# A change to a kernel

A Trainium2 kernel in raw Bass. Each change is traced through the code before it is run; then its result is given, and at the end why.

## The inputs

From the reference program:

~~~python
D_MODEL = 1024
BATCH = 1
SEQ = 256
DEPTH = 2
RET_HEADS = 4
RET_QK_DIM = 128
RET_V_DIM = 256
RET_CHUNK = 128
SB_HEADS = 8
SB_HEAD_DIM = 128
SB_BLOCK = 128
D_FF = 4 * D_MODEL
ROPE_BASE = 10000.0
NORM_EPS = 1e-6
GN_EPS = 1e-5
RET_QK = RET_HEADS * RET_QK_DIM
RET_V = RET_HEADS * RET_V_DIM
SB_W = SB_HEADS * SB_HEAD_DIM
IN_SIZES = (RET_QK, RET_QK, RET_V, RET_V, SB_W, SB_W, SB_W, D_MODEL, D_MODEL)
D_IN = RET_QK * 2 + RET_V * 2 + SB_W * 3 + D_MODEL * 2
DEPTH_2 = 1
D_MIX = D_MODEL
POOL_WINDOWS = (2, 4, 8, 16)
POOL_GROUPS = len(POOL_WINDOWS)
POOL_CH = 64
POOL_WIDTH = POOL_GROUPS * POOL_CH
MAX_WIN = max(POOL_WINDOWS)
HGRN_WIDTH = D_MIX - POOL_WIDTH
HGRN_HEAD_DIM = 128
HGRN_HEADS = HGRN_WIDTH // HGRN_HEAD_DIM
CHUNK = 64
D_FF_2 = 4 * D_MODEL
RMS_EPS = 1e-5
IN_WIDTH = POOL_WIDTH + 4 * HGRN_WIDTH
_drawn_inputs = setup_inputs
def setup_inputs(seed=0):
    out = dict(first_inputs(seed))
    for name, value in second_inputs(seed + 1).items():
        if name != "x":
            out[name + "_2"] = value
    return out
def setup_inputs(seed=0):
    import zlib
    import numpy as np
    out = dict(_drawn_inputs(seed))
    spreads = {}
    factors = {'hgrn_norm_g_2': 2.67}
    for name, (base, spread) in spreads.items():
        noise = np.random.default_rng([zlib.crc32(name.encode()), seed]).standard_normal(out[name].shape)
        drawn = base * np.exp(spread * noise) if base else spread * noise
        out[name] = __import__('jax').numpy.asarray(drawn.astype(out[name].dtype))
    for name, factor in factors.items():
        out[name] = (out[name] * factor).astype(out[name].dtype)
    return out
~~~

## The kernel

This version passes the check below. Parts that the changes do not touch are left out, as marked.

~~~python
import math
from contextlib import ExitStack
import numpy as np
import concourse.bass as bass
from concourse import mybir
F32 = mybir.dt.float32
F32R = mybir.dt.float32r
U32 = mybir.dt.uint32
U8 = mybir.dt.uint8
ALU = mybir.AluOpType
ACT = mybir.ActivationFunctionType
X_AXIS = mybir.AxisListType.X
P = 128
D = 1024
T = 256
TILES = T // P
KT = D // P
DEPTH = 2
HALF = 512
RET_H, SB_H, HG_H = 4, 8, 6
# ... lines 21 to 31 left out
GATE_FLOOR = -40.0
NEVER = -1e9
NORM_EPS, RMS_EPS, GN_EPS = 1e-6, 1e-5, 1e-5
SLOTS = 4
# ... lines 36 to 38 left out
FF_PAIRS = MLP_PIECES // 2
MIX_USES, MLP_USES, MIX2_USES = 36, FF_PAIRS, 12
# ... lines 41 to 46 stand in the diff
        self.terms = tuple(t for t in terms if not isinstance(t[0], int))
    def __add__(self, n):
        return Place(self.fixed + n, *self.terms)
    def slot(self, n):
        assert all(stride % n == 0 for _, stride in self.terms)
        return self.fixed % n
    def count(self, more=0, per=1):
        v = self.fixed // per + more
        for reg, stride in self.terms:
            v = reg * (stride // per) + v
        return v
def constants():
# ... lines 59 to 71 left out
    before = (s < t).astype(f)
# ... lines 73 to 75 left out
    square = np.stack([np.eye(P, dtype=f), np.full((P, P), 1.0 / T, f), later, np.ones((P, P), f)], 1)
# ... lines 77 to 86 left out
def build(nc, x, w_in, p_ret, p_sb, w_out, w_up, w_down, g_mix, g_mlp, g_final, norm_mix_g_2, w_in_2, pool_w_2,
# ... lines 88 to 90 left out
    with ctx:
# ... lines 92 to 95 left out
        at = [0]
        def place(name, shape, dtype, offset=None):
            size = int(np.prod(shape[1:])) * mybir.dt.size(dtype)
            if offset is None:
                offset = at[0]
                at[0] += -(-size // 32) * 32
            assert base + offset + size <= slab_base(nc, 0), name
            return nc.alloc_sbuf_tensor_at(name, shape, dtype, offset=base + offset)
# ... lines 104 to 117 left out
        gain_row = place("gain_row", [P, D], F32, gain_row_at)
        ones_row = place("ones_row", [P, P], F32, gain_row_at + D * 4)
# ... lines 120 to 132 left out
        sq_r = place("sq_r", [P, 4, P], F32R, at[0])
        sq_c = place("sq_c", [P, 4, P], F32)
        ident, mean_w = (sq_c[:, i, :] for i in (0, 1))
        later, ones = sq_r[:, 2, :], sq_r[:, 3, :]
        rope_c = place("rope_c", [P, 2, T], F32)
        levels_c = place("levels_c", [P, TILES, MASKS], F32)
        hcol = place("hcol", [P, 8, HG_H], F32)
        pool_w = place("pool_w", [P, 2, P], F32)
        at[0] = -(-at[0] // ROW) * ROW
        mix_c_at = at[0]
        decay_c = place("decay_c", [P, RET_H, CAUSAL], F32)
        mask_c = place("mask_c", [P, CAUSAL], F32)
        at[0] = -(-at[0] // ROW) * ROW
        sb_at = at[0]
# ... lines 147 to 149 left out
        ret_at = at[0]
        retqkv = place("retqkv", [P, RET_H, 4, T], F32)
        retT = place("retT", [P, RET_H * 2, 2 * T], F32R, ret_at)
        u_at = at[0]
# ... lines 154 to 158 left out
        logw_at = at[0]
        logw = place("logw", [P, 2, CAUSAL], F32)
        var_hi, var_lo = (place(f"var_{n}", [P, T], F32R, at[0] + i * T * 4) for i, n in enumerate(("hi", "lo")))
        wts = place("wts", [P, 2, CAUSAL], F32)
        rs = place("rs", [P, CAUSAL], F32)
        y_at = at[0]
        ry = place("ry", [P, 2, 2, T], F32)
        rest_hi = place("rest_hi", [P, 2, CAUSAL], F32R, at[0])
        rest_lo = place("rest_lo", [P, 2, CAUSAL], F32R, htok_at)
        rsq = place("rsq", [P, 2, T], F32)
        rrstd = place("rrstd", [P, T], F32)
        mean_r = place("mean_r", [P, P], F32R)[:, :]
        gtmp = (place("gtmp", [P, 2, T], F32), place("gtmp_odd", [P, 2, T], F32, logw_at))
        squares_at += 2 * 2 * T * 4
        squares = place("squares", [P, D], F32, squares_at)
        uT = place("uT", [P, 3, 2, 2 * T], F32R, u_at)
        us = place("us", [P, 2, T], F32, y_at)
        junk = place("junk", [P, 2, HALF], F32, y_at)
# ... lines 177 to 180 left out
        at[0] = mix_c_at
        hz = place("hz", [P, TILES, HG_H, P], F32)
        ho = place("ho", [P, HG_H, T], F32, mix_c_at)
        he_at = at[0]
        he = place("he", [P, TILES, HG_H, P], F32)
        hg = place("hg", [P, HG_H, T], F32, he_at)
        hk_at = at[0]
        hk = place("hk", [P, TILES, HG_H, P], F32)
        o_scale = place("o_scale", [P, HG_H, T], F32, hk_at)
        yT_at = at[0]
        k_ring = place("k_ring", [P, K_RING, TILES, HG_H, P], F32)
        yT = place("yT", [P, KT, 2 * T], F32R, yT_at)
# ... lines 193 to 195 left out
        k_cross = place("k_cross", [P, HG_H, P], F32)
        hq = place("hq", [P, TILES, HG_H, P], F32, htok_at + 2 * T * 4)
# ... lines 198 to 209 stand in the diff
        ps = ctx.enter_context(nc.psum_tensor("ps", [P, 8, HALF], F32))
        def sem(name):
            return ctx.enter_context(nc.semaphore(name))
        raw_in = [sem(f"raw_in{i}") for i in range(SLOTS)]
        hi_ready = sem("hi_ready")
        lo_ready = sem("lo_ready")
        piece_used = sem("piece_used")
        pair_act = sem("pair_act")
        pair_free = sem("pair_free")
        consts_in, decay_in, masks_in = sem("consts_in"), sem("decay_in"), sem("masks_in")
# ... lines 220 to 229 stand in the diff
        rstd_ready, root_log, wide_bias, wide_log, wide_root = (
            sem(n) for n in ("rstd_ready", "root_log", "wide_bias", "wide_log", "wide_root"))
# ... lines 232 to 252 left out
        consts2_in, cols_in, pads_zero, pool_w_zero, pool_w_in = (
            sem(n) for n in ("consts2_in", "cols_in", "pads_zero", "pool_w_zero", "pool_w_in"))
        lb_step, pool_step, pool_full, pool_hi = (
# ... lines 256 to 263 stand in the diff
            sem(n) for n in ("o_full", "o_copied", "o_squared", "o_mean", "o_log", "o_rstd", "o_normed", "o_gated",
                             "o_hi", "y_lo"))
# ... lines 266 to 310 left out
        def ring_piece(k):
            assert k != 1
            return Place(DEPTH * LAYER_PIECES + k - (k > 1))
# ... lines 314 to 320 left out
        DIAGS = HG_H // 2
# ... lines 322 to 364 left out
        def _(sp):
            def piece_in(piece, source):
                sp.wait_ge(piece_used, piece.count(1))
                s = piece.slot(SLOTS)
                d = raw[:, s, :].rearrange("p (k c) -> p k c", k=source.shape[1])
                sp.dma_start(d, source).then_inc(raw_in[s], 16)
            def gain_load(n, source, read=None):
                sp.wait_ge(*(read or (h_ready, n.count(1) * 4)))
                sp.dma_start(gain[:, n.slot(2), :], source.partition_broadcast(P)).then_inc(gain_in[n.slot(2)], 16)
# ... lines 374 to 393 left out
            def x_load(t):
                sp.dma_start(xs[:, t, :], xt[t]).then_inc(x_in[t], 16)
            def second_block_ahead():
# ... lines 397 to 405 stand in the diff
                    piece = Place(k, (L, LAYER_PIECES))
                    column = {"rq": 0, "rk": 512, "rv": 1024, "rg": 2048, "sbq": 3072, "sbk": 4096, "sbv": 5120,
                              "ga": 6144, "gb": 7168}.get(kind)
                    if kind in ("sbv", "rv"):
                        source = along(w_in[L], 4 * (i % 2), column + HALF * (i // 2))
                    elif column is not None:
                        source = across(w_in[L], column + 256 * i)
                    elif kind == "wout":
                        source = along(w_out[L], 4 * (i // 2), HALF * (i % 2))
                    else:
                        source = across({"pret": p_ret, "psb": p_sb}[kind][L], 256 * i)
                    if k == 0 and L == 0:
                        d = raw[:, 0, :].rearrange("p (k c) -> p k c", k=4)
                        sp.wait_ge(piece_used, 1)
                        sp.dma_start(d[:, 0:2, :], source[:, 0:2, :]).then_inc(first_half, 16)
                        sp.dma_start(d[:, 2:4, :], source[:, 2:4, :]).then_inc(raw_in[0], 16)
# ... lines 422 to 425 left out
                    if k == 3 and L == 0:
                        sp.dma_start(sq_c[:, 1:4, :], square[:, 1:4]).then_inc(masks_in, 16)
                        sp.dma_start(mask_c[:, :], mask).then_inc(masks_in, 16)
# ... lines 429 to 432 left out
                    if k == 10 and L == 0:
                        sp.dma_start(rope_c[:, :, :], rope).then_inc(consts_in, 16)
                    if k == 14 and L == 0:
                        sp.dma_start(decay_c[:, :, :], decay).then_inc(decay_in, 16)
                    if k == 12 and L == 1:
                        sp.dma_start(levels_c[:, :, :], levels).then_inc(cols_in, 16)
                        for row, part, n in ((LB_LOGIT, hgrn_lb_logits_2, HG_H), (HNORM, hgrn_norm_g_2, HG_H),
                                             (PSCALE, pool_scale_2, 2)):
                            sp.dma_start(hcol[:, row, 0:n], part[0].rearrange("(h p) -> p h", p=P),
                                         allow_slow_non_contiguous=True).then_inc(cols_in, 16)
                    if k == 16 and L == 1:
                        sp.wait_ge(pool_w_zero, 1)
                        for g in range(len(WINDOWS)):
                            lo = 64 * (g % 2)
                            sp.dma_start(pool_w[lo:lo + 64, g // 2, lo:lo + 64], pool_w_2[0, g]).then_inc(pool_w_in, 16)
# ... lines 448 to 478 left out
        def _(pe):
            def mm(o, lhsT, rhs, start, stop):
                return pe.matmul(o, lhsT, rhs, start=start, stop=stop)
# ... lines 482 to 539 left out
            def lo_products(piece, use):
# ... lines 541 to 550 left out
                last.then_inc(*((aside_used, 1) if piece is ASIDE else (piece_used, 1)))
# ... lines 552 to 568 left out
            def down(piece, i, first, slot):
# ... lines 570 to 572 left out
                last.then_inc(piece_used, 1)
            def mlp(n, stage, piece, use, then=None):
# ... lines 575 to 585 left out
                for t in range(TILES):
                    for j, slot in enumerate((1, 0, 2)):
# ... lines 588 to 596 left out
                        if t == 1:
                            last.then_inc(piece_used, 1)
            def out_products(piece, i, t, moving):
# ... lines 600 to 605 stand in the diff
            def out_piece(piece, i, moving=hT):
                for t in range(TILES):
                    last = out_products(piece, i, t, moving)
                last.then_inc(piece_used, 1)
            def out_by_token(n, piece, moving=hT):
                out_products(piece, 2, 0, moving).then_inc(out_full, 1)
                out_products(piece + 1, 3, 0, moving).then_inc(out_full, 1)
                turn_tile(n, 0, 0)
                out_products(piece, 2, 1, moving).then_inc(piece_used, 1)
                turn_tile(n, 0, 1)
                out_products(piece + 1, 3, 1, moving).then_inc(piece_used, 1)
# ... lines 617 to 629 stand in the diff
                if not L:
                    turn_tile(mixer_norm, 0, 0)
                    turn_tile(mixer_norm, 0, 1)
                    mm(ps[:, 1, 0:P], pool_w[:, 0, :], pool_w[:, 0, :], True, True)
                def stage(name, i):
                    pair, head = Place(i, (L, SB_H // 2)), Place(i, (L, RET_H))
                    if name == "sb_scores":
                        pe.wait_ge(pair_free, use_of("sbk", i, L).count(3))
# ... lines 638 to 652 left out
                    elif name == "sb_out":
                        pe.wait_ge(weight_exp, pair.count(1))
                        pe.wait_ge(pair_free, use_of("sbv", 2 * (i // 2), L).count(3))
# ... lines 656 to 667 left out
                    elif name == "ret_out":
# ... lines 669 to 671 left out
                        pe.wait_ge(pair_free, use_of("rv", 2 * (i // 2), L).count(3))
# ... lines 673 to 677 left out
                    elif name == "ret_var":
# ... lines 679 to 683 left out
                        mm(ps[:, 7, 0:T], mean_r, var_lo[:, :], False, True).then_inc(ret_var, 1)
# ... lines 685 to 756 left out
            def joined(piece, use, between):
# ... lines 758 to 768 left out
                last.then_inc(piece_used, 1)
            def pairs(kind, i):
# ... lines 771 to 779 left out
                elif kind == "level":
# ... lines 781 to 786 left out
                    pe.wait_ge(q_ready, DIAGS + i)
# ... lines 788 to 792 left out
                elif kind == "cross":
                    o = ps[:, pair_bank(CROSS):pair_bank(CROSS) + 2, :].rearrange("p b c -> p (b c)")
                    pe.wait_ge(placed_act, CROSS - MASKED - 1)
                    pe.wait_ge(q_ready, DIAGS + CROSS)
# ... lines 797 to 801 left out
            def slot(n):
                for kind, i in PAIR_SLOTS.get(n, ()):
                    if kind == "out":
                        pe.wait_ge(placed_act, CROSS - MASKED + 1)
                        for r in range(DIAGS):
                            for j in range(2):
                                h = 2 * r + j
                                o, c = ps[:, 4 + r, j * T:(j + 1) * T], slice(h * P, (h + 1) * P)
                                mm(o[:, 0:P], hv[:, 0, c], st[:, 0, h, :], True, True)
                                mm(o[:, P:T], hv[:, 0, c], cross[:, h, :], True, False)
                                last = mm(o[:, P:T], hv[:, 1, c], st[:, 1, h, :], False, True)
                            last.then_inc(o_full, 1)
                    elif kind == "mean":
                        pe.wait_ge(pool_step, 9)
                        pe.wait_ge(pool_w_in, 16 * len(WINDOWS))
                        for b in range(2):
                            last = mm(ps[:, 7, b * T:(b + 1) * T], pool_w[:, b, :], pmix[:, b, :], True, True)
# ... lines 819 to 826 stand in the diff
                kind, i = mixer2_piece(k)
                piece, use = k != 1 and ring_piece(k), Place(use0 + mixer2_use(k))
                if kind == "v":
                    hi, lo = split_ready(piece)
                    if i != 1:
                        pe.wait_ge(pair_free, use.count(1))
                    rows, width = (range(4 * i, 4 * i + 4), HALF) if i < 2 else (range(KT), 256)
                    for t in range(TILES):
                        if t == 1:
                            slot(2 * k)
                        for n, kk in enumerate(rows):
                            w = slice(n * width, (n + 1) * width)
                            last = three(ps[:, 2 * use.slot(2) + t, 0:width], hT[:, kk, :], t, hi[:, w], lo[:, w],
                                         kk == 0, kk == KT - 1)
# ... lines 841 to 850 stand in the diff
                slot(2 * k + 1)
            mlp(Place(5), ((1, DEPTH * FF_PAIRS),), ring_piece(MIX2_PIECES), Place(use0 + MIX2_USES))
        @block.scalar
        def _(act):
            def convert(piece):
                s = piece.slot(SLOTS)
                act.wait_ge(raw_in[s], piece.count(1, SLOTS) * 16)
                for half in HALVES:
                    act.activation(w_hi[:, s, half], raw[:, s, half], ACT.Copy).then_inc(hi_ready, 1)
            def carry_cross(piece, use):
                if piece is ASIDE:
                    act.wait_ge(aside_used, 1)
                else:
                    act.wait_ge(piece_used, piece.count(SLOTS + 1))
                b = 2 * use.slot(2)
                act.activation(carry[:, use.slot(2), :, :], ps[:, b:b + 2, T:2 * T], ACT.Copy).then_inc(pair_act, 1)
            def square_sum(n, m, t, c):
                act.wait_ge(x_ready, n.count(0) * 4 + (2 * t + c + 1))
# ... lines 869 to 871 left out
                act.activation(junk[:, c, :], xs[:, t, half], ACT.Square, scale=D ** -0.5,
                               accum_out=sumsq[:, 2 * t + c:2 * t + c + 1]).then_inc(sq_ready, 1)
            def inverse_root(n, t, bias):
                c = slice(t, t + 1)
                act.activation(rstd[:, c], sumsq[:, 2 * t + 1:2 * t + 2], ACT.Ln, bias=bias).then_inc(root_log, 1)
                act.wait_ge(root_log, 2 * n + t + 1)
                act.activation(rstd[:, c], rstd[:, c], ACT.Exp, scale=-0.5).then_inc(rstd_ready, 1)
            def norm_root(n, m, t):
                act.wait_ge(sq_ready, m.count(0) * 4 + 2 * (t + 1))
# ... lines 881 to 887 stand in the diff
                               accum_out=sumsq[:, 2 * t + 1:2 * t + 2]).then_inc(sq_ready, 2)
                act.wait_ge(sq_ready, 2 * (t + 1))
                inverse_root(0, t, norm_eps[:, 0:1])
            def turned_hi(h, t, c, step=1):
                act.wait_ge(h_turned, h.count(0) * 4 + (2 * t + c + 1))
                act.activation(hT[:, 4 * c:4 * c + 4, t * P:(t + 1) * P],
                               ps[:, token_bank(t, c), :].rearrange("p (k c) -> p k c", c=P)[:, :, ::step],
                               ACT.Copy).then_inc(h_hi, 1)
            def mlp(n, h, stage, piece, use, more, aside=False):
# ... lines 897 to 899 left out
                for t in range(TILES):
                    act.wait_ge(x_ready, n.count(1) * 4)
# ... lines 902 to 916 left out
                if aside:
                    act.wait_ge(aside_in, 16)
                    act.activation(aside_hi[:, HALVES[0]], aside_raw[:, HALVES[0]], ACT.Copy)
                    act.activation(aside_hi[:, HALVES[1]], aside_raw[:, HALVES[1]], ACT.Copy).then_inc(aside_hi_ready, 1)
                carry_cross(piece + 27, use + 14)
                convert(piece + 30)
                convert(piece + 31)
# ... lines 924 to 929 stand in the diff
                mixer_norm, here = Place(0, (L, 2)), Place(0, (L, LAYER_PIECES))
# ... lines 931 to 940 left out
                else:
                    first_root(0)
                    act.wait_ge(first_half, 16)
                    act.activation(w_hi[:, 0, HALVES[0]], raw[:, 0, HALVES[0]], ACT.Copy).then_inc(hi_ready, 1)
                    turned_hi(mixer_norm, 0, 0)
                    act.wait_ge(raw_in[0], 16)
                    act.activation(w_hi[:, 0, HALVES[1]], raw[:, 0, HALVES[1]], ACT.Copy).then_inc(hi_ready, 1)
# ... lines 948 to 953 left out
                def stage(name, i):
# ... lines 955 to 960 left out
                    elif name == "sb_rest":
                        act.wait_ge(neg_log_rest, pair.count(1))
                        act.activation(rest_hi[:, :, :], zs[:, :, :], ACT.Copy).then_inc(rest_rounded, 1)
# ... lines 964 to 966 left out
                    elif name == "sb_out":
                        act.wait_ge(sb_out, pair.count(1))
                        act.activation(sbT[:, 2 * i:2 * i + 2, 0:T],
                                       ps[:, 6, :].rearrange("p (j t) -> p j t", j=2), ACT.Copy).then_inc(sb_hi, 1)
                    elif name == "ret_out":
                        act.wait_ge(ret_out, head.count(1))
                        act.activation(rsq[:, :, :], ps[:, 5, :].rearrange("p (e t) -> p e t", e=2),
                                       ACT.Square).then_inc(ret_squared, 1)
                    elif name == "ret_var":
# ... lines 976 to 978 left out
                        act.activation(rrstd[:, :], rrstd[:, :], ACT.Exp, scale=-0.5).then_inc(ret_rstd, 1)
# ... lines 980 to 1028 left out
            def wide_inverse(t):
# ... lines 1030 to 1035 left out
                act.activation(v, v, ACT.Exp, scale=-0.5).then_inc(wide_root, 1)
# ... lines 1037 to 1054 left out
            for t in range(TILES):
                act.wait_ge(rstd_ready, 2 * 2 + (t + 1))
                act.activation(xs[:, t, :], wide[:, t, :], ACT.Copy, scale=rstd[:, t:t + 1]).then_inc(x_ready, 2)
            def taken(piece, use, o, width=T):
                act.wait_ge(piece_used, piece.count(SLOTS + 1))
                b = 2 * use.slot(2)
                act.activation(o, ps[:, b:b + 2, 0:width], ACT.Copy).then_inc(pair_act, 1)
            def taken_by_tile(piece, use, o):
                act.wait_ge(piece_used, piece.count(SLOTS + 1))
                b = 2 * use.slot(2)
                act.activation(o, ps[:, b:b + 2, 0:T].rearrange("p h (t c) -> p h t c", t=TILES),
                               ACT.Copy).then_inc(pair_act, 1)
            def taken_in_order(piece, use, o):
                act.wait_ge(piece_used, piece.count(SLOTS + 1))
                b = 2 * use.slot(2)
                act.activation(o[:, :, 0:P], ps[:, b:b + 2, 0:P], ACT.Copy)
                act.activation(o[:, :, P:T], ps[:, b:b + 2, P:T][:, :, ::-1], ACT.Copy).then_inc(pair_act, 1)
            def forget(i):
                z, e = hz[:, :, 2 * i:2 * i + 2, :], he[:, :, 2 * i:2 * i + 2, :]
                act.wait_ge(f_clamped, i + 1)
                act.activation(e, z, ACT.Exp, scale=-1.0).then_inc(f_exp, 1)
# ... lines 1076 to 1078 left out
                act.activation(z, z, ACT.Exp, scale=-1.0).then_inc(f_sig, 1)
            def forget_bound(i):
                act.wait_ge(f_k, 2 * (i + 1))
                for h in (2 * i, 2 * i + 1):
                    act.activation(hz[:, :, h, :], hz[:, :, h, :], ACT.Identity, scale=hcol[:, ONE_LESS, h:h + 1],
                                   bias=hcol[:, LB, h:h + 1]).then_inc(f_done, 1)
            def silu(n):
                act.wait_ge(silu_clamped, n + 1)
                act.activation(htmp[:, :, :], htmp[:, :, :], ACT.Exp, scale=-1.0).then_inc(silu_exp, 1)
                act.wait_ge(silu_exp, n + 1)
# ... lines 1089 to 1098 stand in the diff
                else:
                    act.wait_ge(k_even, n)
                    act.wait_ge(k_odd, n)
                if n >= K_RING and n < CROSS - 1:
                    act.wait_ge(pairs_full, DIAGS + n - K_RING + 1)
                m = LEVELS[n]
                if n == CROSS - 1:
                    act.activation(k_cross[:, :, m:P], k_level(n)[:, 1, :, m:P], ACT.Copy).then_inc(k_odd, 1)
# ... lines 1107 to 1110 left out
            def put(n):
                act.wait_ge(pairs_full, DIAGS + n)
                o = ps[:, pair_bank(n):pair_bank(n) + 2, :].rearrange("p b c -> p (b c)")[:, 0:HG_H * P]
                if n == CROSS:
                    act.activation(cross[:, :, :], o.rearrange("p (h c) -> p h c", c=P), ACT.Copy).then_inc(placed_act, 1)
                    return
                if n == MASKED:
                    act.wait_ge(placed_dve, DIAGS + MASKED - 1)
# ... lines 1119 to 1125 left out
            def scale_rows(r):
                act.wait_ge(o_mean, r + 1)
                v = o_scale[:, 2 * r:2 * r + 2, :]
                act.activation(v, ps[:, 4 + r, :].rearrange("p (h t) -> p h t", h=2), ACT.Ln, scale=T / P,
                               bias=rms_eps[:, 0:1]).then_inc(o_log, 1)
                act.wait_ge(o_log, r + 1)
                act.activation(v, v, ACT.Exp, scale=-0.5).then_inc(o_rstd, 1)
            def round_rows(r):
                act.wait_ge(o_gated, r + 1)
                act.activation(yT[:, 2 + 2 * r:4 + 2 * r, 0:T], o_square[:, 2 * r:2 * r + 2, :], ACT.Copy).then_inc(o_hi, 1)
            for k in range(MIX2_PIECES):
                kind, i = mixer2_piece(k)
                piece, use = ASIDE if k == 1 else ring_piece(k), Place(use0 + mixer2_use(k))
                h2 = slice(2 * i, 2 * i + 2)
# ... lines 1140 to 1145 left out
                    put(6)
                if k == 11:
# ... lines 1148 to 1154 stand in the diff
                    taken_by_tile(piece, use, by_head(hz, i))
                elif kind == "q":
                    taken_by_tile(piece, use, by_head(hq, i))
                elif kind == "pool":
                    taken_in_order(piece, use, pads[:, 0, :, PAD:])
# ... lines 1160 to 1167 stand in the diff
                    forget(i)
                    if i:
                        forget_bound(i - 1)
                    if i == 2:
                        forget_bound(2)
# ... lines 1173 to 1192 stand in the diff
                    carry_keys(3)
                if k == 8:
# ... lines 1195 to 1198 left out
            mlp(Place(6), Place(5), Place(2), ring_piece(MIX2_PIECES), Place(use0 + MIX2_USES), False)
# ... lines 1200 to 1205 left out
            act.activation(htok[:, 1, HALF:D], htok[:, 1, HALF:D], ACT.Copy, scale=rstd[:, 1:2]).then_inc(last_row, 1)
        @block.gpsimd
        def _(pool):
# ... lines 1209 to 1213 left out
            def mlp(stage, eps):
                for t in range(TILES):
                    c = slice(t, t + 1)
# ... lines 1217 to 1220 left out
            pool.memset(pool_w[:, :, :], 0.0).then_inc(pool_w_zero, 1)
            pool.memset(powers[:, 0:1], -0.5).then_inc(small_set, 1)
            pool.memset(powers[:, 1:2], -1.0).then_inc(small_set, 1)
            pool.memset(rms_eps[:, :], RMS_EPS).then_inc(small_set, 1)
# ... lines 1225 to 1231 stand in the diff
            pool.sem_inc(h_ready, 8)
            pool.sem_inc(gain_in[0], 16)
            pool.sem_inc(row_gained, 4)
            pool.sem_inc(mean_ready, 2)
            for L in range(DEPTH):
                if L:
                    means(Place(L), NORM_EPS)
                else:
                    for t in range(TILES):
                        pool.wait_ge(x_in[t], 16)
                        pool.sem_inc(x_ready, 2)
                for k in range(MIX_PIECES):
                    kind, i = mixer_piece(k)
                    if k == 20 and L == 1:
                        lbs = [hcol[:, r, :] for r in (LB_LOGIT, LB_EXP, LB, ONE_LESS)]
                        pool.wait_ge(cols_in, 64)
                        pool.tensor_tensor(lbs[1], lbs[0], lbs[0], ALU.subtract).then_inc(lb_step, 1)
                        pool.wait_ge(lb_step, 3)
                        pool.tensor_tensor(hcol[:, LB_P, :], lbs[1], hcol[:, LB_INV, :], ALU.mult).then_inc(lb_step, 1)
                        pool.wait_ge(lb_step, 4)
                        pool.tensor_tensor(lbs[2], hcol[:, LB_P, :], hcol[:, LB_P, :], ALU.subtract).then_inc(lb_step, 1)
# ... lines 1253 to 1295 left out
            pool.memset(pads[:, :, :, 0:PAD], 0.0).then_inc(pads_zero, 1)
            mlp(Place(2), norm_eps[:, 1:2])
# ... lines 1298 to 1303 stand in the diff
                    half = HALVES[n]
                    dve.wait_ge(hi_ready, piece.count(0) * 2 + (n + 1))
# ... lines 1306 to 1309 left out
            def split_lo(o, hi, value):
                return dve.tensor_tensor(o, value, hi.bitcast(F32), ALU.subtract)
            def add_cross(use, o):
                dve.wait_ge(pair_act, use.count(1))
                b = 2 * use.slot(2)
                dve.tensor_tensor(o, ps[:, b:b + 2, 0:T], carry[:, use.slot(2), :, :], ALU.add).then_inc(pair_free, 1)
            def quarter(t, c):
                return slice(c * HALF, (c + 1) * HALF)
            def gained(n, h, m, t, c):
                q = quarter(t, c)
                dve.wait_ge(x_ready, n.count(0) * 4 + (2 * t + c + 1))
# ... lines 1321 to 1332 left out
            def down_sum(n, h, stage, piece, t, c):
# ... lines 1334 to 1336 left out
                if (t, c) == (1, 1):
                    dve.wait_ge(piece_used, (piece + 31).count(SLOTS + 1))
                else:
                    dve.wait_ge(down_full, h.count(0, 2) * 3 + (2 * t + c + 1))
                dve.scalar_tensor_tensor(out=xs[:, t, q], in0=ps[:, 4 + 2 * t + c, :], scalar=row_scale[:, t:t + 1],
                                         in1=xs[:, t, q], op0=ALU.mult, op1=ALU.add).then_inc(x_ready, 1)
            def mlp(n, h, stage, piece, use, more, aside=False, late=False):
                def out_row(t, c):
# ... lines 1345 to 1347 left out
                    else:
                        dve.wait_ge(piece_used, (piece + (c - 2)).count(SLOTS + 1))
                    dve.tensor_tensor(xs[:, t, q], ps[:, 4 + 2 * t + c, :], xs[:, t, q], ALU.add).then_inc(x_ready, 1)
                    dve.wait_ge(x_ready, n.count(0) * 4 + (2 * t + c + 1))
# ... lines 1352 to 1637 left out
            def forget_in(i, use):
                z = hz[:, :, 2 * i:2 * i + 2, :]
                if i < 2:
                    dve.wait_ge(pair_act, use.count(1))
                    b = 2 * use.slot(2)
                    dve.tensor_tensor(by_head(hz, i), ps[:, b:b + 2, 0:T].rearrange("p h (t c) -> p h t c", t=TILES),
                                      carry[:, use.slot(2), :, :].rearrange("p h (t c) -> p h t c", t=TILES),
                                      ALU.add).then_inc(pair_free, 1)
                    dve.wait_ge(pair_free, use.count(3))
                else:
                    dve.wait_ge(pair_act, use.count(1))
                    dve.sem_inc(pair_free, 1)
                dve.tensor_scalar(z, z, GATE_FLOOR, None, ALU.max).then_inc(f_clamped, 1)
# ... lines 1651 to 1657 left out
            def span(n):
                if n == 1:
                    dve.wait_ge(f_done, HG_H)
# ... lines 1661 to 1665 left out
            def next_keys(n):
                if n == 0:
                    dve.wait_ge(f_k, HG_H)
                    dve.wait_ge(f_done, HG_H)
# ... lines 1670 to 1673 left out
                if n >= K_RING and n < CROSS - 1:
                    dve.wait_ge(pairs_full, DIAGS + n - K_RING + 1)
                m = LEVELS[n]
                if n == CROSS - 1:
                    dve.tensor_tensor(k_cross[:, :, 0:m], k_level(n)[:, 0, :, 0:m],
                                      spans[n][:, 0, :, 1:2].to_broadcast([P, HG_H, m]), ALU.mult).then_inc(k_even, 1)
# ... lines 1680 to 1683 left out
            def beside(v):
                t = htmp[:, :, :]
                return t if len(v.shape) == 3 else t.rearrange("p a (b c) -> p a b c", b=2)
            def silu_in(n, v, use):
                dve.wait_ge(pair_act, use.count(1))
                dve.sem_inc(pair_free, 1)
# ... lines 1690 to 1695 stand in the diff
                    dve.tensor_tensor(silu_queries(n), twos(hq, n), htmp[:, :, :].rearrange("p a (b two) -> p a b two", two=2),
                                      ALU.mult).then_inc(silu_done, 1)
                else:
                    dve.tensor_tensor(v, v, beside(v), ALU.mult).then_inc(silu_done, 1)
            def twos(tile, i):
                return strided(tile, 2 * i * P, (ROW_HEADS, TILES), (2, P), (1, 2))
            def silu_queries(i):
                return strided(hq3, 2 * i * TRIPLE, (HG_H * TRIPLE, TILES), (3, P), (1, 2))
            def third_of(i, row):
                return strided(hq3, 2 * i * TRIPLE + 2, (row, TILES), (3, P), (1, 1))
            def first_query(i):
                dve.wait_ge(silu_done, i + 1)
# ... lines 1708 to 1713 left out
            def next_query(n):
                dve.wait_ge(q_ready, DIAGS + n)
                if n:
                    dve.wait_ge(pairs_full, DIAGS + n)
# ... lines 1718 to 1726 left out
            def put_diagonal(r):
                dve.wait_ge(pairs_full, r + 1)
                if r == 0:
                    dve.wait_ge(cols_in, 64)
# ... lines 1731 to 1744 left out
            def put(n):
                m = LEVELS[n]
                dve.wait_ge(pairs_full, DIAGS + n)
                dve.wait_ge(placed_dve, DIAGS + n - 1)
# ... lines 1749 to 1775 left out
            def normed(r):
                v = ho[:, 2 * r:2 * r + 2, :]
                dve.wait_ge(o_rstd, r + 1)
                dve.wait_ge(o_copied, r + 1)
                dve.tensor_tensor(v, v, o_scale[:, 2 * r:2 * r + 2, :], ALU.mult).then_inc(o_normed, 1)
# ... lines 1781 to 1787 stand in the diff
                                  ALU.mult).then_inc(o_gated, 1)
            def gated_lo(r):
                v = o_square[:, 2 * r:2 * r + 2, :]
                dve.wait_ge(o_hi, r + 1)
                split_lo(yT[:, 2 + 2 * r:4 + 2 * r, T:2 * T], yT[:, 2 + 2 * r:4 + 2 * r, 0:T], v).then_inc(y_lo, 1)
            for k in range(MIX2_PIECES):
                kind, i = mixer2_piece(k)
                use = Place(use0 + mixer2_use(k))
                h2 = slice(2 * i, 2 * i + 2)
# ... lines 1797 to 1815 left out
                if k == 11:
                    for r in range(DIAGS):
# ... lines 1818 to 1827 stand in the diff
                if kind == "v":
                    next_query(2 * i + 1)
# ... lines 1830 to 1836 stand in the diff
                    keys(0)
                    keys(1)
# ... lines 1839 to 1842 left out
                if kind == "q":
                    silu_out(i, hq[:, :, h2, :])
# ... lines 1845 to 1856 left out
                    next_keys(4)
                if k == 9:
# ... lines 1859 to 1877 stand in the diff
                    gated(2)
                    gated_lo(2)
            dve.wait_ge(x_ready, 4 * 6)
            mlp(Place(6), Place(5), Place(2), ring_piece(MIX2_PIECES), Place(use0 + MIX2_USES), False, late=True)
            last_mlp = (Place(6), Place(5), Place(2), ring_piece(MIX2_PIECES))
# ... lines 1883 to 1903 left out
~~~

## The check

Each version is built for the chip and then run in the instruction-level simulator with its race detector on. The run must end, and the outputs must be finite and agree with the reference within bounds. A version can fail by a data race, a semaphore race, a deadlock, NaN or inf, wrong values, a read of memory that it has not written, or a refusal by the build. The simulator fills memory that was never written with NaN and refuses most reads of bytes that still belong to an earlier tile.

## Change 1, to the kernel above

~~~diff
--- before.py
+++ after.py
@@ -41,6 +41,7 @@
 LAYER_USES = MIX_USES + MLP_USES
 ALL_PIECES = DEPTH * LAYER_PIECES + MIX2_PIECES - 1 + MLP_PIECES
 ASIDE = "f1"
+ROW_AT = 96
 class Place:
     def __init__(self, fixed, *terms):
         self.fixed = fixed + sum(reg * stride for reg, stride in terms if isinstance(reg, int))
@@ -198,12 +199,14 @@
         hq3_at = at[0]
         hq3 = place("hq3", [P, TILES, HG_H, TRIPLE], F32)
         o_square = place("o_square", [P, HG_H, T], F32, hq3_at)
+        o_sq_hi = place("o_sq_hi", [P, HG_H, T], F32R, at[0])
         qp = place("qp", [P, TILES, HG_H, P], F32)
         spans = [hz] + [place(f"span{m}", [P, TILES, HG_H, P // m], F32) for m in LEVELS[1:]]
         hv = place("hv", [P, TILES, HG_H * P], F32)
         st = place("st", [P, TILES, HG_H, P], F32)
         cross = place("cross", [P, HG_H, P], F32)
         htmp = place("htmp", [P, 2, T], F32)
+        o_sq_lo = place("o_sq_lo", [P, HG_H, T], F32R, at[0])
         pads = place("pads", [P, 5, 2, PAD + T], F32)
         pmix = place("pmix", [P, 2, T], F32, carry_at)
         LB_LOGIT, LB_EXP, LB, ONE_LESS, HNORM, PSCALE, LB_INV, LB_P = range(8)
@@ -220,10 +223,11 @@
         x_in = [sem("x_in0"), sem("x_in1")]
         ident_in, row_in, row_spread, first_half = (sem(n) for n in ("ident_in", "row_in", "row_spread", "first_half"))
         gain_in = [sem("gain_in0"), sem("gain_in1")]
-        small_set = sem("small_set")
+        small_set, row_zero = sem("small_set"), sem("row_zero")
         x_ready, row_gained = sem("x_ready"), sem("row_gained")
         sq_ready = sem("sq_ready")
         wide_ready, wide_sq_ready, wide_step = (sem(n) for n in ("wide_ready", "wide_sq_ready", "wide_step"))
+        o_split = sem("o_split")
         first_ready, diagonal_set = (sem(n) for n in ("first_ready", "diagonal_set"))
         first_turned, first_hi, first_lo = (sem(n) for n in ("first_turned", "first_hi", "first_lo"))
         mean_ready = sem("mean_ready")
@@ -256,8 +260,8 @@
             sem(n) for n in ("lb_step", "pool_step", "pool_full", "pool_hi"))
         f_clamped, f_exp, f_soft, f_sig, f_k, f_done, span_done = (
             sem(n) for n in ("f_clamped", "f_exp", "f_soft", "f_sig", "f_k", "f_done", "span_done"))
-        silu_clamped, silu_exp, silu_soft, silu_sig, silu_done, g_scaled = (
-            sem(n) for n in ("silu_clamped", "silu_exp", "silu_soft", "silu_sig", "silu_done", "g_scaled"))
+        silu_clamped, silu_exp, silu_soft, silu_sig, silu_done = (
+            sem(n) for n in ("silu_clamped", "silu_exp", "silu_soft", "silu_sig", "silu_done"))
         q_ready, k_even, k_odd, pairs_full, placed_dve, placed_act = (
             sem(n) for n in ("q_ready", "k_even", "k_odd", "pairs_full", "placed_dve", "placed_act"))
         o_full, o_copied, o_squared, o_mean, o_log, o_rstd, o_normed, o_gated, o_hi, y_lo = (
@@ -397,9 +401,7 @@
                 sp.dma_start(aside_raw[:, :].rearrange("p (k c) -> p k c", k=KT),
                              across(w_in_2[0], 1024 + 256)).then_inc(aside_in, 16)
                 gain_load(Place(5), norm_mix_g_2[0])
-            sp.dma_start(gain_row[0:1, :], g_mix[0:1, :]).then_inc(row_in, 16)
             x_load(0)
-            sp.dma_start(sq_c[:, 0, :], square[:, 0]).then_inc(ident_in, 16)
             for L in range(DEPTH):
                 for k in range(MIX_PIECES):
                     kind, i = mixer_piece(k)
@@ -600,6 +602,10 @@
                 hi, lo = split_ready(piece)
                 for k in range(4):
                     w = slice(k * HALF, (k + 1) * HALF)
+                    if moving is yT and t == 0 and i % 2 == 0 and k % 2 == 0:
+                        pe.wait_ge(y_lo, 2 + i + k // 2)
+                    if moving is yT and i < 2 and k == 0:
+                        pe.wait_ge(o_log, 1 + i if t == 0 else 3)
                     last = three(ps[:, 4 + 2 * t + i % 2, :], moving[:, 4 * (i // 2) + k, :], t, hi[:, w], lo[:, w],
                                  i < 2 and k == 0, i >= 2 and k == 3)
                 return last
@@ -617,13 +623,17 @@
             def causal(bank, lhs0, lhs1, rhs):
                 mm(bank[:, 0:T], lhs0, rhs, True, True)
                 return mm(bank[:, T:CAUSAL], lhs1, rhs[:, P:T], True, True)
+            def fill():
+                mm(ps[:, 1, 0:2 * P], pool_w[:, 0, :], pool_w[:, :, :].rearrange("p b c -> p (b c)"), True, True)
+            pe.wait_ge(pool_w_zero, 1)
+            fill()
             pe.wait_ge(small_set, 7)
+            pe.wait_ge(row_zero, 1)
             pe.wait_ge(row_in, 16)
             for c in range(2):
-                mm(ps[:, 2 + c, :], ones_row[0:1, :], gain_row[0:1, c * HALF:(c + 1) * HALF], True, True).then_inc(row_spread, 1)
-            pe.wait_ge(pool_w_zero, 1)
-            for n in (2 * P, P):
-                mm(ps[:, 1, 0:n], pool_w[:, 0, :], pool_w[:, :, :].rearrange("p b c -> p (b c)")[:, 0:n], True, True)
+                mm(ps[:, 2 + c, :], ones_row[0:ROW_AT + 1, :], gain_row[0:ROW_AT + 1, c * HALF:(c + 1) * HALF],
+                   True, True).then_inc(row_spread, 1)
+            fill()
             pe.wait_ge(ident_in, 16)
             for L in range(DEPTH):
                 mixer_norm = Place(0, (L, 2))
@@ -819,8 +829,9 @@
                         last.then_inc(pool_full, 1)
                         for r in range(DIAGS):
                             pe.wait_ge(o_copied, r + 1)
-                            pe.wait_ge(o_squared, r + 1)
-                            mm(ps[:, 4 + r, :], mean_w, o_square[:, 2 * r:2 * r + 2, :], True, True).then_inc(o_mean, 1)
+                            pe.wait_ge(o_split, r + 1)
+                            mm(ps[:, 4 + r, :], mean_r, o_sq_hi[:, 2 * r:2 * r + 2, :], True, False)
+                            mm(ps[:, 4 + r, :], mean_r, o_sq_lo[:, 2 * r:2 * r + 2, :], False, True).then_inc(o_mean, 1)
                     else:
                         pairs(kind, i)
             for k in range(MIX2_PIECES):
@@ -841,10 +852,8 @@
                     last.then_inc(piece_used, 1)
                 elif kind == "wout":
                     if i < 2:
-                        pe.wait_ge(y_lo, 3)
                         out_piece(piece, i, yT)
                     elif i == 2:
-                        pe.wait_ge(y_lo, 5)
                         out_by_token(Place(5), piece, yT)
                 elif k > 1:
                     joined(piece, use, lambda: slot(2 * k))
@@ -881,7 +890,7 @@
                 act.wait_ge(mean_ready, m.count(0) * 2 + (t + 1))
                 inverse_root(n, t, meansq[:, t:t + 1])
             def first_root(t):
-                act.wait_ge(x_ready, 2 * (t + 1))
+                act.wait_ge(x_in[t], 16)
                 if t:
                     act.wait_ge(sq_ready, 2)
                 act.activation(junk[:, :, :].rearrange("p a b -> p (a b)"), xs[:, t, :], ACT.Square, scale=D ** -0.5,
@@ -924,6 +933,8 @@
                 carry_cross(piece + 28, use + 15)
                 if more:
                     convert(piece + 32)
+            act.dma_start(gain_row[ROW_AT:ROW_AT + 1, :], g_mix[0:1, :]).then_inc(row_in, 16)
+            act.dma_start(sq_c[:, 0, :], square[:, 0]).then_inc(ident_in, 16)
             act.preload_act_table_set("natural_log_exp_and_others")
             act.wait_ge(small_set, 6)
             for L in range(DEPTH):
@@ -1089,10 +1100,6 @@
                 act.activation(htmp[:, :, :], htmp[:, :, :], ACT.Ln, bias=1.0).then_inc(silu_soft, 1)
                 act.wait_ge(silu_soft, n + 1)
                 act.activation(htmp[:, :, :], htmp[:, :, :], ACT.Exp, scale=-1.0).then_inc(silu_sig, 1)
-            def gate_scale(i):
-                act.wait_ge(silu_done, DIAGS + i + 1)
-                for h in (2 * i, 2 * i + 1):
-                    act.activation(hg[:, h, :], hg[:, h, :], ACT.Copy, scale=hcol[:, HNORM, h:h + 1]).then_inc(g_scaled, 1)
             def carry_keys(n):
                 if n == 0:
                     act.wait_ge(f_k, HG_H)
@@ -1148,7 +1155,8 @@
                     for r in range(DIAGS):
                         act.wait_ge(o_full, r + 1)
                         o = ps[:, 4 + r, :].rearrange("p (h t) -> p h t", h=2)
-                        act.activation(o_square[:, 2 * r:2 * r + 2, :], o, ACT.Square).then_inc(o_squared, 1)
+                        act.activation(o_square[:, 2 * r:2 * r + 2, :], o, ACT.Square)
+                        act.activation(o_sq_hi[:, 2 * r:2 * r + 2, :], o, ACT.Square).then_inc(o_squared, 1)
                 if k < 2:
                     carry_cross(piece, use)
                 elif kind == "f":
@@ -1160,8 +1168,10 @@
                 elif kind == "v" and i:
                     width = HALF if i == 1 else 256
                     taken(piece, use, hv[:, :, HALF * (i - 1):HALF * (i - 1) + width], width)
+                elif kind == "g" and i == 0:
+                    taken(piece, use, hg[:, h2, :])
                 elif kind == "g":
-                    taken(piece, use, hg[:, h2, :])
+                    act.sem_inc(pair_act, 1)
                 if k < MIX2_PIECES - 1 and k != 12:
                     convert(ring_piece(k + AHEAD))
                 if kind == "f":
@@ -1173,20 +1183,19 @@
                 if k == 10:
                     put(CROSS)
                 if k == 11:
+                    scale_rows(0)
                     act.wait_ge(pool_full, 1)
                     act.wait_ge(cols_in, 64)
                     for b in range(2):
                         act.activation(yT[:, b, 0:T], ps[:, 7, b * T:(b + 1) * T], ACT.Copy,
                                        scale=hcol[:, PSCALE, b:b + 1]).then_inc(pool_hi, 1)
-                    for r in range(DIAGS):
-                        scale_rows(r)
+                    scale_rows(1)
                     round_rows(0)
+                    scale_rows(2)
                 if kind in ("q", "g"):
                     silu(i + (DIAGS if kind == "g" else 0))
                     if k == 12:
                         convert(ring_piece(k + AHEAD))
-                    if kind == "g":
-                        gate_scale(i)
                 if kind == "q":
                     carry_keys(i)
                 if k == 7:
@@ -1225,7 +1234,7 @@
             pool.memset(gn_eps[:, :], GN_EPS).then_inc(small_set, 1)
             pool.memset(norm_eps[:, 0:1], NORM_EPS).then_inc(small_set, 1)
             pool.memset(norm_eps[:, 1:2], RMS_EPS).then_inc(small_set, 1)
-            pool.memset(ones_row[0:1, :], 1.0).then_inc(small_set, 1)
+            pool.memset(ones_row[:, :], 1.0).then_inc(small_set, 1)
             pool.wait_ge(small_set, 7)
             pool.sem_inc(piece_used, SLOTS)
             pool.sem_inc(pair_free, 2)
@@ -1298,6 +1307,7 @@
             means(Place(3), RMS_EPS)
         @block.vector
         def _(dve):
+            dve.memset(gain_row[0:ROW_AT, :], 0.0).then_inc(row_zero, 1)
             def convert(piece, halves=(0, 1)):
                 s = piece.slot(SLOTS)
                 for n in halves:
@@ -1690,6 +1700,27 @@
                 if n:
                     dve.wait_ge(silu_done, n)
                 dve.tensor_scalar(beside(v), v, GATE_FLOOR, None, ALU.max).then_inc(silu_clamped, 1)
+            def gate_pair(use):
+                return ps[:, 2 * use.slot(2):2 * use.slot(2) + 2, 0:T]
+            def gate_silu_in(i, use):
+                if i == 0:
+                    silu_in(DIAGS, hg[:, 0:2, :], use)
+                    return
+                dve.wait_ge(piece_used, ring_piece(10 + i).count(SLOTS + 1))
+                dve.wait_ge(silu_done, DIAGS + i)
+                dve.tensor_scalar(htmp[:, :, :], gate_pair(use), GATE_FLOOR, None, ALU.max).then_inc(silu_clamped, 1)
+            def gate_silu_out(i, use):
+                dve.wait_ge(silu_sig, DIAGS + i + 1)
+                dve.wait_ge(cols_in, 64)
+                for j in range(2):
+                    h = 2 * i + j
+                    last = dve.scalar_tensor_tensor(out=hg[:, h, :], in0=gate_pair(use)[:, j, :] if i else hg[:, h, :],
+                                                    scalar=hcol[:, HNORM, h:h + 1], in1=htmp[:, j, :],
+                                                    op0=ALU.mult, op1=ALU.mult)
+                last.then_inc(silu_done, 1)
+                if i:
+                    dve.wait_ge(silu_done, DIAGS + i + 1)
+                    dve.sem_inc(pair_free, 1)
             def silu_out(n, v):
                 dve.wait_ge(silu_sig, n + 1)
                 if n < DIAGS:
@@ -1781,7 +1812,7 @@
             def gated(r):
                 v, hs = ho[:, 2 * r:2 * r + 2, :], slice(2 * r, 2 * r + 2)
                 dve.wait_ge(o_normed, r + 1)
-                dve.wait_ge(g_scaled, 2 * (r + 1))
+                dve.wait_ge(silu_done, DIAGS + r + 1)
                 o = o_square[:, hs, :]
                 dve.tensor_tensor(o[:, :, 0:P], v[:, :, 0:P], hg[:, hs, 0:P], ALU.mult)
                 dve.tensor_tensor(o[:, :, P:T], v[:, :, P:T][:, :, ::-1], hg[:, hs, P:T][:, :, ::-1],
@@ -1818,10 +1849,14 @@
                         dve.wait_ge(o_squared, r + 1)
                         dve.tensor_copy(ho[:, 2 * r:2 * r + 2, :],
                                         ps[:, 4 + r, :].rearrange("p (h t) -> p h t", h=2)).then_inc(o_copied, 1)
+                        hs = slice(2 * r, 2 * r + 2)
+                        split_lo(o_sq_lo[:, hs, :], o_sq_hi[:, hs, :], o_square[:, hs, :]).then_inc(o_split, 1)
                 if kind == "f":
                     forget_in(i, use)
-                elif kind in ("q", "g"):
-                    silu_in(i + (DIAGS if kind == "g" else 0), hq[:, :, h2, :] if kind == "q" else hg[:, h2, :], use)
+                elif kind == "q":
+                    silu_in(i, hq[:, :, h2, :], use)
+                elif kind == "g":
+                    gate_silu_in(i, use)
                 elif kind == "pool" or kind == "v" and i:
                     dve.wait_ge(pair_act, use.count(1))
                     dve.sem_inc(pair_free, 1)
@@ -1830,7 +1865,7 @@
                 if k == 9:
                     next_keys(6)
                 if k == 12:
-                    silu_out(DIAGS + 2, hg[:, h2, :])
+                    gate_silu_out(2, use)
                 if k < MIX2_PIECES - 3:
                     convert(ring_piece(k + AHEAD))
                 if k == 1:
@@ -1859,19 +1894,19 @@
                     window(2)
                     window(3)
                 if kind == "g" and i == 0:
-                    silu_out(DIAGS, hg[:, h2, :])
+                    gate_silu_out(0, use)
                 if k == 11:
+                    normed(0)
+                    gated(0)
                     dve.wait_ge(pool_hi, 2)
                     for b in range(2):
                         dve.scalar_tensor_tensor(out=yT[:, b, T:2 * T], in0=ps[:, 7, b * T:(b + 1) * T],
                                                  scalar=hcol[:, PSCALE, b:b + 1], in1=yT[:, b, 0:T].bitcast(F32),
                                                  op0=ALU.mult, op1=ALU.subtract).then_inc(y_lo, 1)
-                    normed(0)
-                    gated(0)
+                    gated_lo(0)
                     normed(1)
                     normed(2)
-                    gated_lo(0)
-                    silu_out(DIAGS + 1, hg[:, h2, :])
+                    gate_silu_out(1, use)
                     gated(1)
                 if k == 12:
                     gated_lo(1)
~~~

### Trace

1. Hunks in order.
- `ROW_AT = 96` is a new constant.
- `o_sq_hi` is placed over `qp`, and `o_sq_lo` over the head of `pads`.
- Semaphores `row_zero` and `o_split` appear; `g_scaled` goes.
- The `row_in` and `ident_in` DMAs move from SP to ACT, and the gain row lands at partition 96.
- `out_products` takes finer `y_lo` waits and new `o_log` waits.
- The start of PE gets `fill()` and a 97-row product.
- The mean over squares becomes two F32R products with `mean_r`.
- The `y_lo` waits at "wout" go.
- `first_root` waits on `x_in[t]`.
- `gate_scale` goes. For g1 and g2, ACT only does `sem_inc(pair_act, 1)`, and DVE reads PSUM itself.
- ACT and DVE are reordered at k = 11.
- The `ones_row` memset covers all partitions, and DVE clears `gain_row[0:96]`.

2. Gain row. The product contracts partitions 0..96. Rows 0..95 are zero after `row_zero`, row 96 is g_mix after `row_in` 16, and `ones_row` is 1.0 everywhere after `small_set` 7. The seven memsets still count seven. Each output row is 95 and one more zeros plus 1.0 times gain, so the value is right. The memset starts at partition 0 and the DMA touches only partition 96, so they are disjoint. PE waits on all three producers.

3. `fill()` reads `pool_w` after `pool_w_zero` 1 and writes bank 1 columns 0..255. No printed line reads that result. The second call repeats the first on the same engine. Closed.

4. Does ACT's `first_root` read xs too early? `act.wait_ge(x_in[t], 16)` is the full count of the single DMA on that semaphore, so the data has landed. The Pool `x_ready` increments still happen for the other engines.

5. Alias sizes. `o_sq_hi` is 6·256·4 = 6144 bytes; `qp` is 2·6·128·4 = 6144, so `spans` is untouched. ACT writes it after `o_full` r+1, and PE issues that after the cross pairs. The Trainium skill says matmuls complete in program order, so PE reads of `qp` are over. `o_sq_lo` is also 6144 bytes, over `pads` rows 0 to 2 (2176 bytes each). DVE writes it at k = 11, after `window(2)` and `window(3)` in an earlier trip. Pool product input is `pmix`, which lies elsewhere, at `carry_at`.

6. Squares. ACT writes `o_square`, then `o_sq_hi`, and increments `o_squared` on the second. DVE waits on it, copies bank 4+r to `ho`, subtracts, and increments `o_split`. PE waits on `o_copied` and `o_split` before overwriting bank 4+r. hi and lo are F32R, and flags True/False then False/True make one group. N = 512 fits one bank.

7. The stationary operand: is `mean_r` alive here? The old line used `mean_w`, which is `sq_c[:, 1, :]`, below `mix_c_at`. `mean_r` is placed after `rrstd`, above `mix_c_at`. The second block restarts with `at[0] = mix_c_at`. From M = `mix_c_at`, the printed placements before `mean_r` are decay 6144, mask 1536, retqkv 16384, logw 3072, wts 3072, rs 1536, ry 4096, rsq 2048 and rrstd 1024, which is 38912 plus the left-out sb and u tiles. `uT` needs 12288 from `u_at`, but may run on over the later tiles.

8. Second-block tiles from M: hz, he and hk 18432; k_ring at least 6144 per entry; k_cross 3072; hq3 18432 if `TRIPLE` is 384; qp 6144; spans about 6000; hv and st 12288; cross 3072; htmp 2048; pads 10880. With two ring entries that is about 92.6 KB, contiguous if the left-out lines 193 to 195 do not move `at`. Eight sb heads of q, k and v at T floats would add 24576, giving `mean_r` an offset around 63 to 76 KB, inside qp, spans, hv or st. Exact offsets depend on left-out lines 147 to 149, 154 to 158 and 193 to 195. No added line rewrites `mean_r` after the second block fills its tiles. This suspicion stays open and serious: if covered, the mean of squares uses activations as weights.

9. Gate path. g1 is k = 11, g2 is k = 12. `gate_silu_in(1)` waits `ring_piece(11).count(SLOTS + 1)`, the last product of that piece, and `silu_done` 4, so `htmp` is free. It clamps PSUM into `htmp`; ACT's three steps give the sigmoid; `gate_silu_out(1)` multiplies raw PSUM, HNORM and `htmp`. That equals the old silu followed by the gain. Only one operand is a PSUM tensor. `pair_free` rises only after `silu_done` 5.

10. Can the bare `sem_inc(pair_act, 1)` at k = 11 overtake g0's activation? Between them ACT runs `silu(3)`, waiting on `silu_clamped` 4, which DVE raises after `pair_act` for g0. Ordered.

11. Bank reuse. "wout" i = 0 writes bank 4 after `o_log` 1 and bank 6 after `o_log` 3; i = 1 writes bank 5 after 2. Bank 7 is written after `y_lo` 2, whose two DVE operations read bank 7 following `pool_hi` 2. All reads closed.

12. `y_lo` counts: pool 2, r0 3, r1 4, r2 5. i = 0, k = 0 waits 2 for rows 0 and 1; k = 2 waits 3 for rows 2 and 3. i = 2 waits 4 and 5 for rows 4..7. i = 1 and 3 follow on the same queue. Correct.

13. Deadlock at k = 11. ACT: scale 0, pool_hi, scale 1, `round_rows(0)` on `o_gated` 1, scale 2, silu. DVE: normed 0, gated 0, pool lo, `gated_lo(0)` on `o_hi` 1, normed 1, normed 2 on `o_rstd` 3, gate out 1 on `silu_sig` 5. Each wait is met by a line whose own waits are earlier. PE's means wait on `o_copied` and `o_split`, issued before DVE waits on g1. At k = 12, `silu(5)` follows `silu_clamped` 6. No cycle.

14. Weighing. Synchronisation, counts and the gate algebra close. The one place without a closing line is `mean_r`, a first-block tile read after second-block tiles have been placed from `mix_c_at` over roughly the same span. Its bytes would be initialised and the accesses ordered, so the sign would be finite wrong normalisation, not a race or NaN. The forecast is wrong values, with real uncertainty because the offsets are not fully printed.

Verdict before the run: it gives wrong values (chance of passing: 42 in 100).

### Result

The version read memory that it had not written, or went out of bounds.

~~~text
RuntimeError: Attempt to read data for sbuf tensor mean_r_99 (id: 57) accessed memory that's potentially conflicting with
  - pads_138 (line 104, 
~~~

## Trying a fix

Steps 7, 8 and 14 found it. The refused read is of `mean_r_99`, id 57; line 104, with `pads_138`, is the allocation call in `place`, and the message is cut there. The covering tile is thus `pads`. The product needs an F32R operand outside the reused span.

~~~diff
--- before.py
+++ after.py
@@ -136,4 +136,5 @@
         ident, mean_w = (sq_c[:, i, :] for i in (0, 1))
         later, ones = sq_r[:, 2, :], sq_r[:, 3, :]
+        mean_sq = sq_r[:, 1, :]
         rope_c = place("rope_c", [P, 2, T], F32)
         levels_c = place("levels_c", [P, TILES, MASKS], F32)
@@ -831,6 +832,6 @@
                             pe.wait_ge(o_copied, r + 1)
                             pe.wait_ge(o_split, r + 1)
-                            mm(ps[:, 4 + r, :], mean_r, o_sq_hi[:, 2 * r:2 * r + 2, :], True, False)
-                            mm(ps[:, 4 + r, :], mean_r, o_sq_lo[:, 2 * r:2 * r + 2, :], False, True).then_inc(o_mean, 1)
+                            mm(ps[:, 4 + r, :], mean_sq, o_sq_hi[:, 2 * r:2 * r + 2, :], True, False)
+                            mm(ps[:, 4 + r, :], mean_sq, o_sq_lo[:, 2 * r:2 * r + 2, :], False, True).then_inc(o_mean, 1)
                     else:
                         pairs(kind, i)
@@ -1846,4 +1847,5 @@
                     pool_means()
                 if k == 11:
+                    dve.tensor_copy(mean_sq, mean_w)
                     for r in range(DIAGS):
                         dve.wait_ge(o_squared, r + 1)
~~~

`sq_r[:, 1, :]` lies below `mix_c_at`, and no second-block tile covers it. DVE writes it as F32R in place from `mean_w`; 1/256 is exact. The copy precedes the first `o_split` increment in the same queue, and PE waits for that count. No space or semaphore count changes. The risk is a left-out later reader of `mean_w`, a missing order with its earlier users, or a fault that the refused read hid. These weigh less than the clear cure. Chance of passing: 77 in 100.

The patched version passed the check.

The patched version passes, which confirms that `mean_sq` serves the second block's product and that no further fault was hidden from the check; it was not run on a chip. The patch cures the fault: the bytes read lie below `mix_c_at`, and no second-block tile covers them. It costs one DVE copy and keeps every part of the change. That no left-out line needs the fp32 view `mean_w` afterwards was assumed, and the pass bears it out. The order of the copy against earlier users of `mean_w` also rests on left-out lines; the check, with its race detector on, found nothing there.

## Why change 1 failed

The deciding rule is the check's own: it refuses most reads of bytes that belong to another tile, whether or not those bytes are initialised. Before the change, what protected the second block's mean was its operand: `mean_w`, a view of `sq_c` below `mix_c_at`, which `at[0] = mix_c_at` leaves alone. The printed reads of `mean_r` were all in the first block. A chip has no tile ownership. It would likely multiply by whatever the second block had last written there and give wrong means; not run.

The trace in hindsight. Steps 7 and 8 suspected the overlap without settling it, and step 14 then named the wrong failure: "Its bytes would be initialised and the accesses ordered, so the sign would be finite wrong normalisation". That describes the arithmetic on a chip. The stated check refuses the read before any comparison of values.

Step 8 guessed "inside qp, spans, hv or st". On its own sum, `pads` begins about 92656 − 10880 = 81776 bytes above `mix_c_at`, beyond its guess of 63 to 76 KB for `mean_r`. The message names `pads`, so the guess missed, though the step marked its offsets as uncertain.

To carry over. When a change makes a later phase read a tile placed for an earlier phase, check whether the allocator was reset below that tile and whether a later tile that covers its bytes is written before the read. Where the checker tracks which tile owns bytes, most such reads are refused before wrong values are compared.
